# A change to a kernel

A Trainium2 kernel in raw Bass. Each change is traced through the code before it is run; then its result is given, and at the end why.

## The inputs

From the reference program:

~~~python
D_MODEL = 2048
BATCH = 1
SEQ = 256
DEPTH = 2
HEAD_DIM = 128
N_Q_HEADS = 8
N_KV_HEADS = 2
GQA_GROUP = N_Q_HEADS // N_KV_HEADS
N_MEM_HEADS = 4
MEM_TOKENS = 256
SGU_GROUPS = 4
SGU_CHUNK = 128
Q_BLOCK = 128
GRID_W = 64
ROPE_THETA = 10000.0
N_BRANCH = 3
EPS = 1e-6
D_FF = -(-8 * D_MODEL // (3 * 256)) * 256
SGU_WIDTH = SGU_GROUPS * HEAD_DIM
Q_WIDTH = N_Q_HEADS * HEAD_DIM
KV_WIDTH = N_KV_HEADS * HEAD_DIM
MEM_WIDTH = N_MEM_HEADS * HEAD_DIM
GATE_WIDTH = N_BRANCH * D_MODEL
IN_WIDTH = 2 * SGU_WIDTH + Q_WIDTH + 2 * KV_WIDTH + MEM_WIDTH + GATE_WIDTH
SPLIT_IDX = [2 * SGU_WIDTH,
             2 * SGU_WIDTH + Q_WIDTH,
             2 * SGU_WIDTH + Q_WIDTH + KV_WIDTH,
             2 * SGU_WIDTH + Q_WIDTH + 2 * KV_WIDTH,
             2 * SGU_WIDTH + Q_WIDTH + 2 * KV_WIDTH + MEM_WIDTH]
kernel_name = "hybrid_gated_sgu_gqa_memxattn_encoder"
_drawn_inputs = setup_inputs
def setup_inputs(seed: int = 0) -> dict:
    key = jax.random.key(seed)
    ks = jax.random.split(key, 24)
    f32 = jnp.float32
    def nrm(k, shape, fan_in):
        return jax.random.normal(k, shape, f32) * (fan_in ** -0.5)
    def gain(k, shape):
        return 1.0 + 0.05 * jax.random.normal(k, shape, f32)
    L = DEPTH
    return {
        "x": jax.random.normal(ks[0], (BATCH, SEQ, D_MODEL), f32),
        "mem": jax.random.normal(ks[1], (BATCH, MEM_TOKENS, D_MODEL), f32),
        "norm_mix": gain(ks[2], (L, D_MODEL)),
        "w_in": nrm(ks[3], (L, D_MODEL, IN_WIDTH), D_MODEL),
        "gate_b": 0.01 * jax.random.normal(ks[4], (L, N_BRANCH, D_MODEL), f32),
        "sgu_norm": gain(ks[5], (L, HEAD_DIM)),
        "sgu_w": nrm(ks[6], (L, SGU_GROUPS, SGU_CHUNK, SGU_CHUNK), SGU_CHUNK),
        "sgu_b": 1.0 + 0.05 * jax.random.normal(ks[7], (L, SGU_GROUPS, SGU_CHUNK), f32),
        "q_norm": gain(ks[8], (L, HEAD_DIM)),
        "k_norm": gain(ks[9], (L, HEAD_DIM)),
        "mem_norm": gain(ks[10], (L, D_MODEL)),
        "w_mem_kv": nrm(ks[11], (L, D_MODEL, 2 * MEM_WIDTH), D_MODEL),
        "mq_norm": gain(ks[12], (L, HEAD_DIM)),
        "mk_norm": gain(ks[13], (L, HEAD_DIM)),
        "w_br_sgu": nrm(ks[14], (L, SGU_WIDTH, D_MODEL), SGU_WIDTH),
        "w_br_attn": nrm(ks[15], (L, Q_WIDTH, D_MODEL), Q_WIDTH),
        "w_br_mem": nrm(ks[16], (L, MEM_WIDTH, D_MODEL), MEM_WIDTH),
        "w_out": nrm(ks[17], (L, D_MODEL, D_MODEL), D_MODEL),
        "norm_ffn": gain(ks[18], (L, D_MODEL)),
        "w_gate_up": nrm(ks[19], (L, D_MODEL, 2 * D_FF), D_MODEL),
        "w_down": nrm(ks[20], (L, D_FF, D_MODEL), D_FF),
    }
def setup_inputs(seed=0):
    import zlib
    import numpy as np
    out = dict(_drawn_inputs(seed))
    spreads = {}
    factors = {'gate_b': 8.0,
     'q_norm': 8.0,
     'k_norm': 8.0,
     'mem_norm': 8.0,
     'mq_norm': 8.0,
     'mk_norm': 8.0}
    for name, (base, spread) in spreads.items():
        noise = np.random.default_rng([zlib.crc32(name.encode()), seed]).standard_normal(out[name].shape)
        drawn = base * np.exp(spread * noise) if base else spread * noise
        out[name] = __import__('jax').numpy.asarray(drawn.astype(out[name].dtype))
    for name, factor in factors.items():
        out[name] = (out[name] * factor).astype(out[name].dtype)
    return out
~~~

## The kernel

This version passes the check below. Parts that the changes do not touch are left out, as marked.

~~~python
from contextlib import ExitStack
import numpy as np
import concourse.bass as bass
from concourse import mybir
F32 = mybir.dt.float32
F32R = mybir.dt.float32r
I32 = mybir.dt.int32
ALU = mybir.AluOpType
ACT = mybir.ActivationFunctionType
AX_X = mybir.AxisListType.X
P = 128
DEPTH = 2
D = 2048
SEQ = 256
TB = SEQ // P
HD = 128
# ... lines 17 to 20 left out
D_FF = 5632
# ... lines 22 to 26 left out
COLS = 512
KT = D // P
UNIT_KT = 4
HALF_KT = 2
UNIT = UNIT_KT * COLS
HALF = HALF_KT * COLS
NC = D // COLS
FULL = KT // HALF_KT
RAW_SLOTS = 4
DMA_RING = 2048
SPLIT_SLOTS = 4
ACT_GROUPS = D_FF // COLS
PART = 4
LAST = ACT_GROUPS - 2 * PART
SQ = 32
QUADS = P // SQ
MEMROW_UNIT, XT_UNIT, X_UNIT = RAW_SLOTS + 2, RAW_SLOTS + 3, 3 * RAW_SLOTS
TR_Y0 = 6 + NC
U_AT, U_OUT = 18, 38
# ... lines 46 to 51 stand in the diff
def units_of(w, chunk):
    k = w.shape[0] // (UNIT_KT * P)
    return (w[:, chunk * COLS:(chunk + 1) * COLS].reshape(k, UNIT_KT, P, COLS)
            .transpose(0, 2, 1, 3).reshape(k, P, UNIT))
def layer_stream(w_in, w_mem, w_sgu, w_attn, w_mbr, w_out, w_gu, w_down):
    z = [0, 1, 4, 5, 2, 3]
    g = [[(w_in, len(z) + NC * b + c) for c in range(NC)] for b in range(N_BRANCH)]
    order = [(w_mem, 0), (w_mem, 1)] + [(w_in, c) for c in z] + g[0] + [g[1][0]]
# ... lines 60 to 66 left out
    early, late = w_gu[:EARLY * COLS], w_gu[EARLY * COLS:]
    order += [(early, 0), (early, ACT_GROUPS), (late, 0), (late, ACT_GROUPS)]
    for j0, n in PARTS:
        for j in range(j0, j0 + n):
            if j > 0:
# ... lines 72 to 79 stand in the diff
            order += [(w_down[j0 * COLS:], c) for c in range(2, NC)]
# ... lines 81 to 86 stand in the diff
    for j_ in range(j0_, j0_ + n_):
        FFN_ORDER += [("b", j_)] + ([("a", j_ + 1)] if j_ + 1 < ACT_GROUPS else [])
    FFN_ORDER += [(p_, c_) for c_ in range(NC)]
FFN_ACC = {name: (2, 0, 1)[i % 3] for i, name in enumerate(FFN_ORDER)}
LAST_ACC = FFN_ACC[len(PARTS) - 1, NC - 1]
V_MEM, V_MIX, V_FFN, V_MQ, V_MK, V_SGUB = 0, KT, 2 * KT, 3 * KT, 3 * KT + 1, 3 * KT + 2
N_VEC = V_SGUB + SGU_G
HEADS_AT = 8 * FULL
POOL_FROM, POOL_TO = HEADS_AT + (NC + 1 + 9) * FULL, HEADS_AT + (NC + 1 + 9 + 2 + NC) * FULL + 12
BIAS_FREE = [HEADS_AT + FULL * c + 4 for c in range(1, NC + 1)]
# ... lines 97 to 107 stand in the diff
    def add(self, name, k=1):
        self.n[name] = self.n.get(name, 0) + k
    def at(self, name, more=0, times=1):
        return self.n.get(name, 0) * times + more
def trunk(nc, weights, x_in, xT_in, mem_in, memT_in, vecs_in, gains_in, sguT_in, rope_in, bias_in, out):
    with ExitStack() as ctx:
        def sb(name, shape, dt=F32):
            return ctx.enter_context(nc.sbuf_tensor(name, shape, dt))
        def psum(name, shape):
            return ctx.enter_context(nc.psum_tensor(name, shape, F32))
        def sem(name):
            return ctx.enter_context(nc.semaphore(name))
        raw = sb("raw", [P, RAW_SLOTS, UNIT])
        w_hi = sb("w_hi", [P, SPLIT_SLOTS, HALF], F32R)
        w_lo = sb("w_lo", [P, SPLIT_SLOTS, HALF], F32R)
        a_hi = sb("a_hi", [P, KT, SEQ], F32R)
        a_lo = sb("a_lo", [P, KT, SEQ], F32R)
        b_hi = sb("b_hi", [P, KT, SEQ], F32R)
        b_lo = sb("b_lo", [P, KT, SEQ], F32R)
# ... lines 127 to 140 stand in the diff
        stats = sb("stats", [P, 192])
# ... lines 142 to 147 stand in the diff
        uT = rows[:, R_V, :, :].rearrange("p t n -> p (t n)").rearrange("p (k s) -> p k s", k=SGU_G)
        yT = [rows[:, r, :, :].rearrange("p t n -> p (t n)").rearrange("p (k s) -> p k s", k=4)
              for r in (R_MQ, R_KV, R_Q, R_TMP)]
        v_rows = rows[:, R_KV, :, N_KV * HD:COLS]
# ... lines 152 to 161 left out
        den = stats[:, 84:88].rearrange("p (b t) -> p b t", t=TB)
        inv = stats[:, 88:92].rearrange("p (b t) -> p b t", t=TB)
        roles = [((a_hi, a_lo), (b_hi, b_lo)), ((b_hi, b_lo), (a_hi, a_lo))]
# ... lines 165 to 170 stand in the diff
        hi_ready, lo_ready, half_used = sem("hi_ready"), sem("lo_ready"), sem("half_used")
        pool_lo = sem("pool_lo")
        taken = [sem(f"taken{i}") for i in range(3)]
        tr_done, tr_free = sem("tr_done"), sem("tr_free")
        op_hi = sem("op_hi")
        heads_turned, u_turned = sem("heads_turned"), sem("u_turned")
        mem_ready, head_ready = sem("mem_ready"), sem("head_ready")
        rows_ready = sem("rows_ready")
        sig_ready = sem("sig_ready")
        sgu_done, sums_done, rs_ready = sem("sgu_done"), sem("sums_done"), sem("rs_ready")
        mem_loaded = [sem(f"mem_loaded{s}") for s in range(FULL)]
        second_loaded = [sem(f"second_loaded{s}") for s in range(RAW_SLOTS)]
        quarter_loaded, first_hi, first_ready = sem("quarter_loaded"), sem("first_hi"), sem("first_ready")
        first_op = sem("first_op")
        tail_ready = sem("tail_ready")
        y_turned, y_ready = sem("y_turned"), sem("y_ready")
        xT_loaded, h_ready = sem("xT_loaded"), sem("h_ready")
        x_loaded, memrow_loaded = sem("x_loaded"), sem("memrow_loaded")
        vecs_loaded, rope_loaded, layer_loaded = sem("vecs_loaded"), sem("rope_loaded"), sem("layer_loaded")
        bias_loaded, bias_used = [sem("bias_loaded0"), sem("bias_loaded1")], sem("bias_used")
        ident_ready = sem("ident_ready")
        scored, low_ready, exp_done = sem("scored"), sem("low_ready"), sem("exp_done")
        inv_ready, prob_ready = sem("inv_ready"), sem("prob_ready")
# ... lines 194 to 200 stand in the diff
            return m[:, TB * (a % 2):TB * (a % 2) + TB, :]
        def value_kt(a):
            return MEM_V_KT + a if a < N_MEM else KV_V_KT + (a - N_MEM) // GROUP
# ... lines 204 to 209 left out
        def columns(c):
            return slice(c * COLS, (c + 1) * COLS) if isinstance(c, int) else bass.ds(c * COLS, COLS)
# ... lines 212 to 215 left out
        def _(sp):
            stream = weights.rearrange("l u p n -> (l u) p n")
            def load_memory(s):
                kt = slice(s * HALF_KT, (s + 1) * HALF_KT)
# ... lines 220 to 226 stand in the diff
                sp.dma_start(raw[:, s, :], stream[u]).then_inc(raw_loaded[s], 16)
            sp.dma_start(raw[:, 0, 0:COLS], stream[0, :, 0:COLS]).then_inc(raw_loaded[0], 16)
            sp.dma_start(raw[:, 0, COLS:HALF], stream[0, :, COLS:HALF]).then_inc(quarter_loaded, 16)
            for s in range(RAW_SLOTS):
                if s > 0:
                    sp.dma_start(raw[:, s, 0:HALF], stream[s, :, 0:HALF]).then_inc(raw_loaded[s], 16)
                    load_memory(2 * s)
                sp.dma_start(raw[:, s, HALF:], stream[s, :, HALF:]).then_inc(second_loaded[s], 16)
# ... lines 235 to 250 left out
            for c in range(NC - 1):
                sp.wait_ge(x_final, c + 1)
                sp.dma_start(out_rows[:, :, columns(c)], x[:, :, columns(c)]).then_inc(stored, 16)
            sp.wait_ge(x_final, NC)
            sp.dma_start(out_rows[:, 0, columns(NC - 1)], x[:, 0, columns(NC - 1)]).then_inc(stored, 16)
            sp.wait_ge(x_final, NC + 1)
            sp.dma_start(out_rows[:, 1, D - COLS:D - COLS // 2], x[:, 1, D - COLS:D - COLS // 2]).then_inc(stored, 16)
            sp.wait_ge(stored, 16 * (NC - 1 + TB + 1))
        @block.gpsimd
        def _(pool):
# ... lines 261 to 277 left out
            def split_to(position):
                while n.n.get("half", 0) < position:
                    h = n.n.get("half", 0)
# ... lines 281 to 287 stand in the diff
            pool.wait_ge(half_used, FULL)
            pool.sem_inc(load_step, 1)
            pool.dma_start(rope[:, :, :, :], rope_in).then_inc(rope_loaded, 16)
            for layer in range(DEPTH):
                pool.wait_ge(scored, n.at("head", 1))
                pool.sem_inc(load_step, 1)
                pool.dma_start(sguT, sguT_in[layer]).then_inc(layer_loaded, 16)
# ... lines 295 to 301 stand in the diff
                    if a in (3, 7, 11):
                        load_bias(2 + a // 4, layer)
# ... lines 304 to 310 stand in the diff
            def half(acc_i, hi, lo, kt, first, last):
                at = n.at("half")
                slot = at % SPLIT_SLOTS
                for k in range(HALF_KT):
                    if at == 0 and k == 0:
                        pe.wait_ge(first_op, 1)
                        pe.wait_ge(first_ready, 1)
                    elif k == 0 and on_pool(at):
                        pe.wait_ge(pool_lo, pool_before(at + 1))
                    elif k == 0 or at == 0:
                        pe.wait_ge(lo_ready, at + 1 - pool_before(at + 1))
                    if at == 0 and k == 1:
                        pe.wait_ge(mem_ready, 1)
                    wh = w_hi[:, slot, k * COLS:(k + 1) * COLS]
                    wl = w_lo[:, slot, k * COLS:(k + 1) * COLS]
                    for t in range(TB):
                        o = acc[acc_i][:, t, :]
                        tok = slice(t * P, (t + 1) * P)
                        pe.matmul(o, hi[:, kt + k, tok], wh, start=first and k == 0, stop=False)
                        pe.matmul(o, hi[:, kt + k, tok], wl, start=False, stop=False)
                        mm = pe.matmul(o, lo[:, kt + k, tok], wh, start=False, stop=last and k == HALF_KT - 1)
                mm.then_inc(half_used, 1)
                n.add("half")
            def last_pair(acc_i, hi, lo, kt):
                at = n.at("half")
                for t in range(TB):
                    o = acc[acc_i][:, t, :]
                    tok = slice(t * P, (t + 1) * P)
                    for h in range(2):
                        if t == 0:
                            pe.wait_ge(lo_ready, at + h + 1 - pool_before(at + h + 1))
                        for k in range(HALF_KT):
                            wh = w_hi[:, (at + h) % SPLIT_SLOTS, columns(k)]
                            wl = w_lo[:, (at + h) % SPLIT_SLOTS, columns(k)]
                            row = kt + h * HALF_KT + k
                            pe.matmul(o, hi[:, row, tok], wh, start=False, stop=False)
                            pe.matmul(o, hi[:, row, tok], wl, start=False, stop=False)
                            mm = pe.matmul(o, lo[:, row, tok], wh, start=False, stop=h == 1 and k == HALF_KT - 1)
                    if t == 0:
# ... lines 350 to 355 stand in the diff
                    n.add(f"acc{acc_i}")
                for h in range(first, halves if upto is None else upto):
                    if h in need:
                        pe.wait_ge(tr_free, n.at("tr", 1 - need[h]))
                    half(acc_i, hi, lo, kt + h * HALF_KT, h == 0, h == halves - 1)
            def transposes(src, blocks=4):
                pe.wait_ge(tr_free, n.at("tr", 1))
# ... lines 363 to 376 left out
            def wait_taken(acc_i):
                pe.wait_ge(taken[acc_i], n.at(f"acc{acc_i}", 1))
            def head_scores(a):
                if a >= 2:
                    pe.wait_ge(exp_done, n.at("head", -1))
                for t in range(TB):
# ... lines 383 to 387 left out
                    mm = pe.matmul(scores[:, a % 2, t * SEQ:(t + 1) * SEQ], q_, k_, start=True, stop=True)
                mm.then_inc(scored, 1)
                n.add("head")
            def head_turn(a):
                pe.wait_ge(prob_ready, n.at("turned", 1))
                if a == 0:
                    pe.wait_ge(tr_free, n.at("tr", 1))
# ... lines 395 to 402 left out
            def head_values(a):
# ... lines 404 to 409 left out
                hi, lo = B
                for k in range(TB):
# ... lines 412 to 415 left out
                    mm = pe.matmul(o, v_hi, probT(lo, a)[:, k, :], start=False, stop=k == TB - 1)
                mm.then_inc(oT_done, 1)
# ... lines 418 to 422 left out
            for layer in range(DEPTH):
                A, B = roles[layer]
# ... lines 425 to 446 left out
                for g in range(SGU_G):
                    mm = pe.matmul(acc[2][:, g // 2, g % 2 * SEQ:(g % 2 + 1) * SEQ],
                                   sguT[:, g * P:(g + 1) * P], rows[:, R_V, :, g * HD:(g + 1) * HD],
                                   start=True, stop=True)
                mm.then_inc(sgu_done, 1)
# ... lines 452 to 495 left out
                first, second = FFN_ACC["a", 0], FFN_ACC["b", 0]
# ... lines 497 to 500 left out
                for p, (j0, groups) in enumerate(PARTS):
                    for j in range(j0, j0 + groups):
                        if j > 0:
                            chunk(FFN_ACC["b", j], *A)
                        n.add("tr")
                        if j + 1 < ACT_GROUPS:
# ... lines 507 to 515 stand in the diff
                        chunk(acc_of[1], *B, halves=halves, upto=halves - 2)
                        chunk(acc_of[0], *B, halves=halves, first=halves - 2, need={halves - 2: 0})
                        chunk(acc_of[1], *B, halves=halves, first=halves - 2)
                        for c in range(2, NC):
                            if layer < DEPTH - 1 or c < NC - 1:
# ... lines 521 to 525 left out
        def _(act):
            n = Counts()
            act.dma_start(vecs_all[:, :, :], vecs_in).then_inc(vecs_loaded, 16)
            for s in range(2):
                kt = slice(s * HALF_KT, (s + 1) * HALF_KT)
# ... lines 531 to 547 stand in the diff
                n.add("tr")
                act.wait_ge(tr_done, n.at("tr"))
            def op_gain(hi, kt0, gain):
                wait_tr()
# ... lines 552 to 566 left out
            def op_plain(hi):
                wait_tr()
                act.activation(hi, tr[:, :, :], ACT.Copy).then_inc(op_hi, 1)
            def turn_out(dst, scale=1.0, blocks=4):
                wait_tr()
                act.activation(dst, tr[:, 0:blocks, :], ACT.Copy, scale=scale).then_inc(tr_free, 1)
            def take_out(acc_i, r, func, sums=None, spare=None):
# ... lines 574 to 583 left out
                last.then_inc(taken[acc_i], 1)
                n.add(f"acc{acc_i}")
            def wait_taken(acc_i):
                n.add(f"acc{acc_i}")
                act.wait_ge(taken[acc_i], n.at(f"acc{acc_i}", 1))
# ... lines 589 to 599 left out
            def head_pT(a):
# ... lines 601 to 603 left out
                act.activation(probT(m_hi, a), pT_ps, ACT.Copy).then_inc(pT_hi, 1)
                n.add("pT")
            def head_out(a):
                act.wait_ge(oT_done, n.at("oT", 1))
                act.activation(m_hi[:, head_kt(a), :], oT_ps[:, a % 2, :], ACT.Copy).then_inc(op_hi, 1)
# ... lines 609 to 611 left out
            for layer in range(DEPTH):
                (h_hi, h_lo), (m_hi, m_lo) = roles[layer]
                if layer == 0:
                    act.wait_ge(ident_ready, 1)
                    act.activation(stats[:, 110:111], prob_b[:, 0, 0:1], ACT.Copy)
                    act.wait_ge(raw_loaded[0], 16)
                    act.activation(w_hi[:, 0, 0:COLS], raw[:, 0, 0:COLS], ACT.Copy).then_inc(first_hi, 1)
                    act.wait_ge(vecs_loaded, 16)
                    act.wait_ge(mem_loaded[0], 16)
                    for kt in range(HALF_KT):
                        act.activation(b_hi[:, kt, :], memT[:, kt, :], ACT.Copy,
                                       scale=vecs_all[:, 0, V_MEM + kt:V_MEM + kt + 1]).then_inc(op_hi, 1)
# ... lines 624 to 629 stand in the diff
                    split(4)
                    act.wait_ge(memrow_loaded, 16)
                    row_sums(mem_rows, 0, ss_mem)
# ... lines 633 to 721 left out
                def op_y(c):
                    act.wait_ge(y_turned, NC * layer + c + 1)
                    act.activation(m_hi[:, 4 * c:4 * c + 4, :], yT[c], ACT.Copy).then_inc(op_hi, 1)
# ... lines 725 to 754 left out
                def sigmoid_inner(j, ahead=4, behind=4):
                    split(ahead)
                    chunk_done(4)
                    for t in range(TB):
                        last = act.activation(rows[:, R_U, t, :], acc[FFN_ACC["a", j]][:, t, :], ACT.Sigmoid,
                                              scale=rs_ffn[:, t:t + 1])
                    last.then_inc(sig_ready, 1)
                    split(behind)
                split(8)
                act.wait_ge(rs_ready, n.at("layer", 2, 2))
                for p, (j0, groups) in enumerate(PARTS):
                    for j in range(j0, j0 + groups):
                        if j == 0:
                            sigmoid_inner(j, 0, 6)
                        else:
                            if j > j0:
                                sigmoid_inner(j)
                            else:
# ... lines 773 to 781 stand in the diff
                            if layer + 1 < DEPTH and k % 2 == 0:
                                op_mem(layer + 1, k // 2)
                for name in FFN_ORDER:
                    n.add(f"acc{FFN_ACC[name]}")
# ... lines 786 to 791 left out
        def _(dve):
            n = Counts()
            for s in (*taken, tr_free, scored):
                dve.sem_inc(s, 1)
# ... lines 796 to 809 stand in the diff
                n.add("op")
                dve.wait_ge(op_hi, n.at("op"))
            def op_gain(hi, lo, kt0, gain):
                wait_hi()
                for k in range(kt0, kt0 + 4):
                    last = dve.scalar_tensor_tensor(out=lo[:, k, :], in0=tr[:, k - kt0, :],
                                                    scalar=vecs_all[:, layer, gain + k:gain + k + 1],
                                                    in1=hi[:, k, :].bitcast(F32), op0=ALU.mult, op1=ALU.subtract)
                last.then_inc(tr_free, 1)
            def op_first(kt0):
                wait_hi()
                for k in range(kt0, kt0 + 4):
                    last = dve.scalar_tensor_tensor(out=a_lo[:, k, :], in0=xT[:, k, :],
# ... lines 823 to 825 left out
            def op_mem(of, s):
                wait_hi()
                hi, lo = roles[of][1]
                for kt in range(s * HALF_KT, (s + 1) * HALF_KT):
                    last = dve.scalar_tensor_tensor(out=lo[:, kt, :], in0=memT[:, kt, :],
# ... lines 831 to 835 left out
            def x_of(c):
                return x[:, :, columns(c)]
# ... lines 838 to 843 left out
            def turn(of, part):
                if part == 0:
                    dve.drain()
                    dve.wait_ge(tr_free, n.at("tr", 1))
# ... lines 848 to 854 left out
            def op_plain(kt):
                wait_hi()
                dve.tensor_tensor(m_lo[:, kt, :], tr[:, :, :], m_hi[:, kt, :].bitcast(F32), ALU.subtract
                                  ).then_inc(tr_free, 1)
            def rsqrt(out_, sums, width, times=None):
# ... lines 860 to 862 left out
                dve.drain()
                dve.tensor_scalar(b.bitcast(I32), v.bitcast(I32), 1, None, ALU.logical_shift_right)
                dve.drain()
                dve.tensor_scalar(g.bitcast(I32), b.bitcast(I32), -1.0, SEED, ALU.mult, ALU.add)
                for _ in range(3):
                    dve.drain()
                    dve.scalar_tensor_tensor(out=b, in0=g, scalar=-0.5, in1=g, op0=ALU.mult, op1=ALU.mult)
                    dve.drain()
                    dve.tensor_tensor(b, b, v, ALU.mult)
                    dve.drain()
                    last = dve.scalar_tensor_tensor(out=g, in0=b, scalar=1.5, in1=g, op0=ALU.add, op1=ALU.mult)
                if times is not None:
                    dve.drain()
# ... lines 876 to 879 left out
            def head_sums(r, tmp, heads=4):
                dve.tensor_tensor(by_head(tmp, heads), by_head(r, heads), by_head(r, heads), ALU.mult)
                dve.drain()
                dve.tensor_reduce(ss[:, 0:TB * heads].rearrange("p (t h) -> p t h", h=heads), by_head(tmp, heads),
                                  AX_X, ALU.add)
                dve.drain()
# ... lines 886 to 889 left out
            def rotate(r, tmp, tmp2, which, heads, blocks=range(TB)):
# ... lines 891 to 902 left out
                dve.drain()
                for t in blocks:
                    last = dve.tensor_tensor(rows[:, r, t, 0:heads * HD], rows[:, tmp, t, 0:heads * HD],
                                             rows[:, tmp2, t, 0:heads * HD], ALU.add)
                return last
            def rotate_block(r, spare, which, heads, t):
# ... lines 909 to 918 left out
                dve.drain()
                dve.tensor_tensor(rows[:, r, t, 0:heads * HD], rows[:, spare, 0, 0:heads * HD],
                                  rows[:, spare, 1, 0:heads * HD], ALU.add)
            def take_scaled(acc_i, dst, factor):
# ... lines 923 to 925 left out
                last.then_inc(taken[acc_i], 1)
                n.add(f"acc{acc_i}")
            def take_gate(acc_i, dst, k, lead=4):
                chunk_done(lead)
                dve.wait_ge(bias_loaded[k % 2], n.at(f"bias{k % 2}", 16, 16))
                for t in range(TB):
                    last = dve.scalar_tensor_tensor(out=dst[:, t, :], in0=acc[acc_i][:, t, :],
                                                    scalar=rs_x[:, t:t + 1], in1=bias[:, k % 2, :],
                                                    op0=ALU.mult, op1=ALU.add)
                last.then_inc(taken[acc_i], 1)
                dve.drain().then_inc(bias_used, 1)
                n.add(f"acc{acc_i}")
                n.add(f"bias{k % 2}")
            def take_x(acc_i, c):
                xc = x[:, :, columns(c)]
                last = dve.tensor_tensor(xc, acc[acc_i][:, :, :], xc, ALU.add)
                n.add(f"acc{acc_i}")
                return last
            def wait_taken(acc_i):
                n.add(f"acc{acc_i}")
                dve.wait_ge(taken[acc_i], n.at(f"acc{acc_i}", 1))
            def head_max(a):
# ... lines 948 to 950 left out
                dve.drain()
# ... lines 952 to 960 left out
            def values_lo(kt0, heads, src):
                n.add("v")
                dve.wait_ge(v_hi_ready, n.at("v"))
                dve.tensor_tensor(by_token(m_lo, kt0, heads), by_value_head(src),
                                  by_token(m_hi, kt0, heads).bitcast(F32), ALU.subtract).then_inc(v_ready, 1)
# ... lines 966 to 969 left out
            def head_out(a):
                wait_hi()
                dve.tensor_tensor(m_lo[:, head_kt(a), :], oT_ps[:, a % 2, :], m_hi[:, head_kt(a), :].bitcast(F32),
                                  ALU.subtract).then_inc(head_ready, 1)
# ... lines 974 to 986 left out
            for layer in range(DEPTH):
                (h_hi, h_lo), (m_hi, m_lo) = roles[layer]
                if layer == 0:
                    dve.wait_ge(first_hi, 1)
                    dve.tensor_tensor(w_lo[:, 0, 0:COLS], raw[:, 0, 0:COLS], w_hi[:, 0, 0:COLS].bitcast(F32),
                                      ALU.subtract).then_inc(first_ready, 1)
                    dve.wait_ge(vecs_loaded, 16)
                    for kt, done in ((0, first_op), (1, mem_ready)):
                        wait_hi()
                        dve.scalar_tensor_tensor(out=b_lo[:, kt, :], in0=memT[:, kt, :],
                                                 scalar=vecs_all[:, 0, V_MEM + kt:V_MEM + kt + 1],
                                                 in1=b_hi[:, kt, :].bitcast(F32), op0=ALU.mult,
                                                 op1=ALU.subtract).then_inc(done, 1)
                    dve.wait_ge(hi_ready, 1)
# ... lines 1001 to 1006 stand in the diff
                    split(6)
                    n.add("sums")
                    dve.wait_ge(sums_done, n.at("sums"))
# ... lines 1010 to 1022 left out
                    dve.drain()
# ... lines 1024 to 1026 left out
                else:
                    split(4)
                    chunk_done()
                    take_x(LAST_ACC, NC - 1).then_inc(taken[LAST_ACC], 1)
# ... lines 1031 to 1061 left out
                dve.drain()
# ... lines 1063 to 1087 left out
                dve.drain()
                split(1)
                for t in range(TB):
                    for g in range(SGU_G):
                        v_ = rows[:, R_V, t, g * HD:(g + 1) * HD]
                        last = dve.scalar_tensor_tensor(out=v_, in0=v_, scalar=rs[:, 4 * t + g:4 * t + g + 1],
# ... lines 1094 to 1098 left out
                for g in range(SGU_G):
                    u_ = rows[:, R_U, :, g * HD:(g + 1) * HD]
                    sp_ = acc[2][:, g // 2, g % 2 * SEQ:(g % 2 + 1) * SEQ].rearrange("p (t d) -> p t d", t=TB)
                    last = dve.scalar_tensor_tensor(out=u_, in0=sp_, scalar=vecs_all[:, layer, V_SGUB + g:V_SGUB + g + 1],
# ... lines 1103 to 1183 left out
                def op_y(c):
                    wait_hi()
                    dve.tensor_tensor(m_lo[:, 4 * c:4 * c + 4, :], yT[c], m_hi[:, 4 * c:4 * c + 4, :].bitcast(F32),
                                      ALU.subtract).then_inc(y_ready, 1)
                def gates(c):
# ... lines 1189 to 1198 left out
                    dve.tensor_tensor(yc, yc, acc[0][:, :, :], ALU.mult).then_inc(taken[0], 1)
                    n.add("acc0")
                def branch(acc_i, r, c):
                    yc = y_rows[:, :, columns(c)]
                    dve.tensor_tensor(rows[:, r, :, :], rows[:, r, :, :], acc[acc_i][:, :, :], ALU.mult
                                      ).then_inc(taken[acc_i], 1)
                    n.add(f"acc{acc_i}")
                    dve.drain()
                    return dve.tensor_tensor(yc, yc, rows[:, r, :, :], ALU.add)
                for c in range(NC - 1):
# ... lines 1209 to 1215 left out
                    dve.drain()
# ... lines 1217 to 1228 left out
                dve.drain()
# ... lines 1230 to 1236 left out
                take_x(X_ACC[0], 0).then_inc(taken[X_ACC[0]], 1)
# ... lines 1238 to 1241 left out
                take_x(X_ACC[1], 1).then_inc(taken[X_ACC[1]], 1)
# ... lines 1243 to 1250 left out
                for c in range(2, NC):
                    chunk_done()
                    take_x(X_ACC[c], c).then_inc(taken[X_ACC[c]], 1)
# ... lines 1254 to 1262 left out
                dve.drain()
                rsqrt(rs_ffn, ss_sum, D).then_inc(rs_ready, 1)
                def take_inner(acc_i, r):
                    for t in range(TB):
                        last = dve.scalar_tensor_tensor(out=rows[:, r, t, :], in0=acc[acc_i][:, t, :],
                                                        scalar=rs_ffn[:, t:t + 1], in1=rows[:, R_U, t, :],
                                                        op0=ALU.mult, op1=ALU.mult)
                    last.then_inc(taken[acc_i], 1)
                    n.add(f"acc{acc_i}")
                def gate_inner(j, ahead=5, behind=3):
                    split(ahead)
                    wait_sig()
                    take_inner(FFN_ACC["a", j], R_U)
                    split(behind)
                def add_x(p, c, before, after):
                    split(before)
                    chunk_done()
                    i = FFN_ACC[p, c]
                    take_x(i, c).then_inc(taken[i], 1)
# ... lines 1282 to 1287 stand in the diff
                            gate_inner(j, 8, 0)
                            dve.drain()
                            split(1)
                        else:
                            if j > j0:
                                gate_inner(j)
                            else:
                                add_x(p - 1, NC - 1, 4, 4)
                            split(4)
                        chunk_done()
                        take_inner(FFN_ACC["b", j], R_MQ)
# ... lines 1299 to 1309 stand in the diff
                            if layer + 1 < DEPTH and k % 2 == 1:
                                op_mem(layer + 1, k // 2)
                            if k in (5, 7, 13):
                                add_x(p, (5, 7, 13).index(k), 0, 0)
# ... lines 1314 to 1318 left out
            dve.tensor_tensor(xc[:, 0, :], acc[LAST_ACC][:, 0, :], xc[:, 0, :], ALU.add).then_inc(x_final, 1)
# ... lines 1320 to 1324 left out
def rope_tables():
    half = HD // 2
# ... lines 1327 to 1343 left out
        at = 0
# ... lines 1345 to 1374 left out
~~~

## The check

Each version is built for the chip and then run in the instruction-level simulator with its race detector on. The run must end, and the outputs must be finite and agree with the reference within bounds. A version can fail by a data race, a semaphore race, a deadlock, NaN or inf, wrong values, a read of memory that it has not written, or a refusal by the build. The simulator fills memory that was never written with NaN and refuses most reads of bytes that still belong to an earlier tile.

## Change 1, to the kernel above

~~~diff
--- before.py
+++ after.py
@@ -46,6 +46,10 @@
 MEM_V_KT, KV_V_KT = 10, 14
 PARTS = ((0, PART), (PART, PART), (2 * PART, LAST))
 EARLY = NC - 1
+PAIR_ORDER = ((0, 1), (0, 2), (1, 1), (0, 0), (1, 0), (0, 3), (1, 2), (1, 3))
+SEVEN_AT = PAIR_ORDER.index((0, 0))
+SEVEN = 7
+EXTRA = SEVEN - 4
 X_ACC = (0, 1, 2, 0)
 WARM_UP = 5
 SEED = float(0x5F3759DF)
@@ -72,8 +76,9 @@
                 order.append(b[j])
             if j + 1 < ACT_GROUPS:
                 order.append(a[j + 1])
-        if j0 + n < ACT_GROUPS:
-            order += [(w_down[j0 * COLS:(j0 + n) * COLS], c) for c in range(NC)]
+        if n == PART:
+            for c0 in range(0, NC, 2):
+                order += [(w_down[(j0 + g) * COLS:(j0 + g + 1) * COLS], c0 + c) for c, g in PAIR_ORDER]
         else:
             early, late = w_down[j0 * COLS:(j0 + n - 1) * COLS], w_down[(j0 + n - 1) * COLS:]
             order += [(early, 0), (early, 1), (late, 0), (late, 1)]
@@ -81,6 +86,14 @@
     return order
 N_UNITS = (2 * KT + 6 * KT + 3 * NC * KT + NC * (4 + 4 + 8) + NC * KT + 2 * ACT_GROUPS * KT
            + NC * D_FF // P) // UNIT_KT
+SEVEN_UNITS = []
+u_ = N_UNITS - (2 * ACT_GROUPS * KT + NC * D_FF // P) // UNIT_KT + 2 * KT // UNIT_KT
+for j0_, n_ in PARTS:
+    u_ += (2 * n_ - (j0_ == 0) - (j0_ + n_ == ACT_GROUPS)) * KT // UNIT_KT
+    if n_ == PART:
+        SEVEN_UNITS += [u_ + SEVEN_AT, u_ + 2 * PART + SEVEN_AT]
+    u_ += NC * n_
+LAYER_HALVES = 2 * N_UNITS + EXTRA * len(SEVEN_UNITS)
 MEM_UNIT = N_UNITS - 3 * NC * PART
 FFN_ORDER = [("a", 0)]
 for p_, (j0_, n_) in enumerate(PARTS):
@@ -97,11 +110,15 @@
 for c_ in range(NC - 1):
     BIAS_FREE += [HEADS_AT + FULL * (5 + 3 * c_) + 4, HEADS_AT + FULL * (5 + 3 * c_) + 11]
 def on_pool(h):
-    r = h % (2 * N_UNITS)
+    r = h % LAYER_HALVES
     return r % 4 == 0 and POOL_FROM <= r < POOL_TO
-POOL_HALVES = [h for h in range(DEPTH * 2 * N_UNITS) if on_pool(h)]
+POOL_HALVES = [h for h in range(DEPTH * LAYER_HALVES) if on_pool(h)]
 def pool_before(h):
     return sum(1 for p_ in POOL_HALVES if p_ < h)
+def halves_done(u):
+    layer, r = divmod(u, N_UNITS)
+    r += r in SEVEN_UNITS
+    return layer * LAYER_HALVES + 2 * (r + 1) + EXTRA * sum(1 for s_ in SEVEN_UNITS if s_ < r)
 class Counts:
     def __init__(self):
         self.n = {}
@@ -127,14 +144,14 @@
         x = sb("x", [P, TB, D])
         y = sb("y", [P, TB * D])
         rows = sb("rows", [P, 6, TB, COLS])
-        mem_v = sb("mem_v", [P, TB, COLS])
+        s_hi = sb("s_hi", [P, 4, HALF_KT, P], F32R)
+        s_lo = sb("s_lo", [P, 4, HALF_KT, P], F32R)
         mem_kT = sb("mem_kT", [P, N_MEM, SEQ])
         mem_qT = sb("mem_qT", [P, N_MEM, SEQ])
         kT = sb("kT", [P, N_KV, SEQ])
         qT = sb("qT", [P, N_Q, SEQ])
         prob_b = sb("prob_b", [P, TB, SEQ])
         rope = sb("rope", [P, 2, TB, HD])
-        turns = sb("turn", [P, 4, TB, HD])
         vecs_all = sb("vecs_all", [P, DEPTH, N_VEC])
         ident = sb("ident", [P, P])
         bias = sb("bias", [P, 2, COLS])
@@ -142,6 +159,12 @@
         R_U, R_V, R_KV, R_MQ, R_Q = 0, 1, 2, 3, 4
         R_MK, R_TMP = R_Q, R_Q + 1
         y_rows = y[:, :].rearrange("p (t n) -> p t n", t=TB)
+        mem_v = y_rows[:, :, 2 * COLS:3 * COLS]
+        turns = y_rows[:, :, 3 * COLS:4 * COLS].rearrange("p t (i d) -> p i t d", i=4)
+        a_raw = mem_qT[:, :, :]
+        upper_sums = mem_qT[:, :, :].rearrange("p i s -> p (i s)").rearrange("p (t n) -> p t n", t=TB)
+        lower_sums = mem_kT[:, :, :].rearrange("p i s -> p (i s)").rearrange("p (t n) -> p t n", t=TB)
+        s_raw = mem_kT[:, :, :].rearrange("p i (k t) -> p i k t", k=HALF_KT)
         xT = x[:, :, :].rearrange("p t d -> p (t d)").rearrange("p (k s) -> p k s", k=KT)
         memT = y[:, :].rearrange("p (k s) -> p k s", k=KT)
         mem_rows = rows[:, 0:4, :, :].rearrange("p a t n -> p (a t n)").rearrange("p (t n) -> p t n", t=TB)
@@ -165,6 +188,7 @@
         acc = [psum(f"acc{i}", [P, TB, COLS]) for i in range(3)]
         tr = psum("tr", [P, 4, SEQ])
         scores = acc[2]
+        tr_banks = tr[:, :, :].rearrange("p k s -> p (k s)").rearrange("p (b n) -> p b n", b=2)
         pT_ps = tr[:, 0:2, :]
         oT_ps = tr[:, 2:4, :]
         raw_loaded = [sem(f"raw_loaded{s}") for s in range(RAW_SLOTS)]
@@ -194,7 +218,11 @@
         pT_done, pT_hi, pT_ready, oT_done = sem("pT_done"), sem("pT_hi"), sem("pT_ready"), sem("oT_done")
         v_hi_ready, v_ready, u_ready = sem("v_hi_ready"), sem("v_ready"), sem("u_ready")
         stored, x_final = sem("stored"), sem("x_final")
+        t_ready, a_copied, s_sums = sem("t_ready"), sem("a_copied"), sem("s_sums")
+        s_hi_ready, s_ready, first_copied = sem("s_hi_ready"), sem("s_ready"), sem("first_copied")
         load_step = sem("load_step")
+        def raw_half(r):
+            return raw[:, r // 2 % RAW_SLOTS, r % 2 * HALF:(r % 2 + 1) * HALF]
         def prob(a):
             return rows[:, R_Q, :, 0:SEQ] if a % 2 == 0 else prob_b[:, :, :]
         def probT(m, a):
@@ -220,7 +248,7 @@
                 sp.dma_start(memT[:, kt, :], memT_in[:, kt, :]).then_inc(mem_loaded[s], 16)
             def load_unit(u):
                 s = u % RAW_SLOTS
-                freed = 2 * (u - RAW_SLOTS) + 2
+                freed = halves_done(u - RAW_SLOTS)
                 sp.wait_ge(lo_ready, freed - pool_before(freed))
                 if on_pool(freed - 2):
                     sp.wait_ge(pool_lo, pool_before(freed))
@@ -281,7 +309,7 @@
                     if on_pool(h):
                         pool.wait_ge(hi_ready, h + 1)
                         pool.tensor_tensor(w_lo[:, h % SPLIT_SLOTS, :],
-                                           raw[:, h // 2 % RAW_SLOTS, h % 2 * HALF:(h % 2 + 1) * HALF],
+                                           raw_half(h - h // LAYER_HALVES * (LAYER_HALVES - 2 * N_UNITS)),
                                            w_hi[:, h % SPLIT_SLOTS, :].bitcast(F32), ALU.subtract
                                            ).then_inc(pool_lo, 1)
                     n.add("half")
@@ -295,7 +323,7 @@
                 pool.dma_start(gains, gains_in[layer].to_broadcast([P, 3 * HD])).then_inc(layer_loaded, 16)
                 load_bias(0, layer)
                 load_bias(1, layer)
-                at = layer * 2 * N_UNITS
+                at = layer * LAYER_HALVES
                 for a in range(N_HEADS):
                     split_to(at + HEADS_AT + 2 * a + 10)
                     scale_head(a)
@@ -304,7 +332,7 @@
                 for k in range(5, N_BRANCH * NC):
                     split_to(at + BIAS_FREE[k - 2] + 1)
                     load_bias(k, layer)
-                split_to(at + 2 * N_UNITS)
+                split_to(at + LAYER_HALVES)
         @block.tensor
         def _(pe):
             n = Counts()
@@ -350,6 +378,39 @@
                         mm.then_inc(tail_ready, 1)
                 mm.then_inc(half_used, 2)
                 n.add("half", 2)
+            def group(acc_i, hi, lo, g, first=False, last=False):
+                if first:
+                    pe.wait_ge(taken[acc_i], n.at(f"acc{acc_i}", 1))
+                    n.add(f"acc{acc_i}")
+                half(acc_i, hi, lo, 4 * g, first, False)
+                half(acc_i, hi, lo, 4 * g + HALF_KT, False, last)
+            def product(o, hi, lo, first=False):
+                at = n.at("half")
+                slot = at % SPLIT_SLOTS
+                pe.wait_ge(lo_ready, at + 1 - pool_before(at + 1))
+                for k in range(HALF_KT):
+                    wh, wl = w_hi[:, slot, columns(k)], w_lo[:, slot, columns(k)]
+                    pe.matmul(o, hi[:, k, :], wh, start=first and k == 0, stop=False)
+                    pe.matmul(o, hi[:, k, :], wl, start=False, stop=False)
+                    mm = pe.matmul(o, lo[:, k, :], wh, start=False, stop=first and k == HALF_KT - 1)
+                mm.then_inc(half_used, 1)
+                n.add("half")
+            def seven_products(left, right, spare, hi, lo):
+                pe.wait_ge(taken[spare], n.at(f"acc{spare}", 1))
+                n.add(f"acc{spare}")
+                pe.wait_ge(tr_free, n.at("tr", 1))
+                n.add("tr")
+                n.add("seven")
+                pe.wait_ge(s_ready, (n.at("seven") + 1) // 2)
+                upper, lower = slice(0, HALF_KT), slice(HALF_KT, 2 * HALF_KT)
+                t0, t1 = slice(0, P), slice(P, 2 * P)
+                product(tr_banks[:, 0, :], hi[:, upper, t0], lo[:, upper, t0], True)
+                product(acc[left][:, 0, :], hi[:, lower, t0], lo[:, lower, t0])
+                product(acc[right][:, 0, :], s_hi[:, 3, :, :], s_lo[:, 3, :, :])
+                product(tr_banks[:, 1, :], s_hi[:, 2, :, :], s_lo[:, 2, :, :], True)
+                product(acc[spare][:, 1, :], s_hi[:, 0, :, :], s_lo[:, 0, :, :], True)
+                product(acc[spare][:, 0, :], s_hi[:, 1, :, :], s_lo[:, 1, :, :], True)
+                product(acc[left][:, 1, :], hi[:, lower, t1], lo[:, lower, t1])
             def chunk(acc_i, hi, lo, halves=FULL, kt=0, first=0, upto=None, need=()):
                 if first == 0:
                     pe.wait_ge(taken[acc_i], n.at(f"acc{acc_i}", 1))
@@ -507,9 +568,16 @@
                             chunk(FFN_ACC["a", j + 1], *A)
                     acc_of = [FFN_ACC[p, c] for c in range(NC)]
                     if groups == PART:
-                        chunk(acc_of[0], *B, need={0: 1, 6: 0})
-                        for c in range(1, NC):
-                            chunk(acc_of[c], *B)
+                        pe.wait_ge(tr_free, n.at("tr"))
+                        for c in range(0, NC, 2):
+                            left, right = acc_of[c], acc_of[c + 1]
+                            group(left, *B, 1, first=True)
+                            group(left, *B, 2)
+                            group(right, *B, 1, first=True)
+                            seven_products(left, right, 3 - left - right, *B)
+                            group(left, *B, 3, last=True)
+                            group(right, *B, 2)
+                            group(right, *B, 3, last=True)
                     else:
                         halves = 2 * groups
                         chunk(acc_of[0], *B, halves=halves, upto=halves - 2, need={0: 1})
@@ -531,17 +599,33 @@
                 act.dma_start(memT[:, kt, :], memT_in[:, kt, :]).then_inc(mem_loaded[s], 16)
             def split(halves):
                 for _ in range(halves):
-                    h = n.n.get("half", 0)
-                    slot, part = h // 2 % RAW_SLOTS, h % 2
-                    if part == 0:
-                        act.wait_ge(raw_loaded[slot], 16 * (h // (2 * RAW_SLOTS) + 1))
-                    elif h < 2 * RAW_SLOTS:
-                        act.wait_ge(second_loaded[slot], 16)
+                    h, r = n.at("half"), n.at("raw")
+                    if r % 2 == 0:
+                        wait_raw(r)
+                    elif r < 2 * RAW_SLOTS:
+                        act.wait_ge(second_loaded[r // 2 % RAW_SLOTS], 16)
                     if h >= SPLIT_SLOTS:
                         act.wait_ge(half_used, h - SPLIT_SLOTS + 1)
-                    act.activation(w_hi[:, h % SPLIT_SLOTS, :], raw[:, slot, part * HALF:(part + 1) * HALF],
-                                   ACT.Copy).then_inc(hi_ready, 1)
+                    act.activation(w_hi[:, h % SPLIT_SLOTS, :], raw_half(r), ACT.Copy).then_inc(hi_ready, 1)
                     n.add("half")
+                    n.add("raw")
+            def wait_raw(r):
+                act.wait_ge(raw_loaded[r // 2 % RAW_SLOTS], 16 * (r // (2 * RAW_SLOTS) + 1))
+            def split_seven():
+                r = n.at("raw")
+                wait_raw(r)
+                wait_raw(r + 2)
+                for i, part in enumerate((0, 1, 3, 3, 2, 0, 1)):
+                    h = n.at("half")
+                    act.wait_ge(half_used, h - SPLIT_SLOTS + 1)
+                    if i >= 3:
+                        n.add("t")
+                        act.wait_ge(t_ready, n.at("t"))
+                    act.activation(w_hi[:, h % SPLIT_SLOTS, :], raw_half(r + part), ACT.Copy).then_inc(hi_ready, 1)
+                    n.add("half")
+                n.add("raw", 4)
+                act.wait_ge(half_used, n.at("half", 1 - SEVEN))
+                act.activation(upper_sums[:, 0, :], tr_banks[:, 0, :], ACT.Copy).then_inc(first_copied, 1)
             def chunk_done(lead):
                 act.wait_ge(half_used, n.at("half", -lead))
             def wait_tr():
@@ -624,6 +708,7 @@
                     act.wait_ge(quarter_loaded, 16)
                     act.activation(w_hi[:, 0, COLS:HALF], raw[:, 0, COLS:HALF], ACT.Copy).then_inc(hi_ready, 1)
                     n.add("half")
+                    n.add("raw")
                     for s in range(1, FULL):
                         split(1)
                         op_mem(0, s)
@@ -773,9 +858,19 @@
                                 split(FULL)
                             split(FULL)
                         op_plain(m_hi[:, kts(j - j0), :])
+                        if j == j0 and groups == PART:
+                            act.activation(a_raw, tr[:, :, :], ACT.Copy).then_inc(a_copied, 1)
+                            n.add("s")
+                            act.wait_ge(s_sums, n.at("s"))
+                            act.activation(s_hi[:, :, :, :], s_raw, ACT.Copy).then_inc(s_hi_ready, 1)
                     if groups == PART:
-                        sigmoid_inner(j0 + groups)
-                        split((NC - 1) * FULL)
+                        sigmoid_inner(j0 + groups, 4, 2)
+                        split_seven()
+                        split(12)
+                        split_seven()
+                        split(6)
+                        n.add(f"acc{FFN_ACC[p, 2]}")
+                        n.add(f"acc{FFN_ACC[p, 1]}")
                     else:
                         for k in range(2 * groups * NC - FULL):
                             split(1)
@@ -796,14 +891,31 @@
             dve.sem_inc(bias_used, 2)
             def split(halves):
                 for _ in range(halves):
-                    h = n.n.get("half", 0)
-                    slot, part = h // 2 % RAW_SLOTS, h % 2
                     dve.wait_ge(hi_ready, n.at("half", 1))
-                    if not on_pool(h):
-                        dve.tensor_tensor(w_lo[:, h % SPLIT_SLOTS, :], raw[:, slot, part * HALF:(part + 1) * HALF],
-                                          w_hi[:, h % SPLIT_SLOTS, :].bitcast(F32), ALU.subtract
-                                          ).then_inc(lo_ready, 1)
+                    if not on_pool(n.at("half")):
+                        low_part(n.at("raw"))
                     n.add("half")
+                    n.add("raw")
+            def low_part(r):
+                slot = n.at("half") % SPLIT_SLOTS
+                dve.tensor_tensor(w_lo[:, slot, :], raw_half(r), w_hi[:, slot, :].bitcast(F32), ALU.subtract
+                                  ).then_inc(lo_ready, 1)
+            def split_seven():
+                r = n.at("raw")
+                b11, b21, b12, b22 = [raw_half(r + i) for i in range(4)]
+                for i, part in enumerate((0, 1, 3, 3, 2, 0, 1)):
+                    dve.wait_ge(hi_ready, n.at("half", 1))
+                    low_part(r + part)
+                    n.add("half")
+                    if i == 2:
+                        dve.tensor_tensor(b22, b22, b12, ALU.subtract).then_inc(t_ready, 1)
+                        dve.tensor_tensor(b12, b12, b11, ALU.subtract).then_inc(t_ready, 1)
+                        dve.drain()
+                        dve.tensor_tensor(b11, b22, b11, ALU.add).then_inc(t_ready, 1)
+                    if i == 3:
+                        dve.drain()
+                        dve.tensor_tensor(b21, b21, b11, ALU.subtract).then_inc(t_ready, 1)
+                n.add("raw", 4)
             def chunk_done(lead=4):
                 dve.wait_ge(half_used, n.at("half", -lead))
             def wait_hi():
@@ -1001,6 +1113,7 @@
                     dve.tensor_tensor(w_lo[:, 0, COLS:HALF], raw[:, 0, COLS:HALF], w_hi[:, 0, COLS:HALF].bitcast(F32),
                                       ALU.subtract).then_inc(lo_ready, 1)
                     n.add("half")
+                    n.add("raw")
                     for s in range(1, FULL):
                         split(1)
                         op_mem(0, s)
@@ -1282,6 +1395,47 @@
                     if layer == DEPTH - 1 and p == len(PARTS) - 1:
                         dve.drain().then_inc(x_final, 1)
                     split(after)
+                def seven_operands():
+                    a11, a12 = a_raw[:, 0:HALF_KT, 0:P], a_raw[:, HALF_KT:, 0:P]
+                    a21, a22 = a_raw[:, 0:HALF_KT, P:], a_raw[:, HALF_KT:, P:]
+                    dve.wait_ge(a_copied, n.at("s", 1))
+                    dve.tensor_tensor(s_raw[:, 0, :, :], a21, a22, ALU.add)
+                    dve.tensor_tensor(s_raw[:, 2, :, :], a11, a21, ALU.subtract)
+                    dve.drain()
+                    dve.tensor_tensor(s_raw[:, 1, :, :], s_raw[:, 0, :, :], a11, ALU.subtract)
+                    dve.drain()
+                    dve.tensor_tensor(s_raw[:, 3, :, :], a12, s_raw[:, 1, :, :], ALU.subtract).then_inc(s_sums, 1)
+                def seven_operands_lo():
+                    n.add("s")
+                    dve.wait_ge(s_hi_ready, n.at("s"))
+                    dve.tensor_tensor(s_lo[:, :, :, :], s_raw, s_hi[:, :, :, :].bitcast(F32), ALU.subtract
+                                      ).then_inc(s_ready, 1)
+                def down_pair(p, c):
+                    left, right = FFN_ACC[p, c], FFN_ACC[p, c + 1]
+                    spare = 3 - left - right
+                    p7, p6, p5 = tr_banks[:, 1, :], acc[spare][:, 0, :], acc[spare][:, 1, :]
+                    at = n.at("half")
+                    split_seven()
+                    split(2)
+                    dve.wait_ge(half_used, at + SEVEN - 1)
+                    n.add("copied")
+                    dve.wait_ge(first_copied, n.at("copied"))
+                    dve.tensor_tensor(lower_sums[:, 0, :], p6, upper_sums[:, 0, :], ALU.add)
+                    dve.drain()
+                    dve.tensor_tensor(upper_sums[:, 1, :], p7, lower_sums[:, 0, :], ALU.add).then_inc(tr_free, 1)
+                    n.add("tr")
+                    split(1)
+                    dve.drain()
+                    dve.tensor_tensor(lower_sums[:, 1, :], p5, upper_sums[:, 1, :], ALU.add)
+                    dve.tensor_tensor(lower_sums[:, 0, :], p5, lower_sums[:, 0, :], ALU.add).then_inc(taken[spare], 1)
+                    n.add(f"acc{spare}")
+                    split(1)
+                    dve.tensor_tensor(x_of(c), upper_sums, x_of(c), ALU.add)
+                    split(1)
+                    dve.drain()
+                    dve.tensor_tensor(x_of(c + 1), lower_sums, x_of(c + 1), ALU.add)
+                    split(1)
+                    add_x(p, c, 0, 0)
                 for p, (j0, groups) in enumerate(PARTS):
                     for j in range(j0, j0 + groups):
                         if j == 0:
@@ -1299,11 +1453,16 @@
                         for part in range(QUADS):
                             turn(rows_of(R_MQ), part)
                             split(1)
+                        if j == j0 and groups == PART:
+                            seven_operands()
                         op_plain(kts(j - j0))
+                        if j == j0 and groups == PART:
+                            seven_operands_lo()
                     if groups == PART:
-                        gate_inner(j0 + groups)
-                        for c in range(NC - 1):
-                            add_x(p, c, 4, 4)
+                        gate_inner(j0 + groups, 5, 1)
+                        down_pair(p, 0)
+                        add_x(p, 1, 4, 2)
+                        down_pair(p, 2)
                     else:
                         for k in range(2 * groups * NC - FULL):
                             split(1)
~~~

### Trace

1. Hunks in order.
 - Constants: `PAIR_ORDER`, `SEVEN_AT` = 3, `EXTRA` = 3.
 - `layer_stream` reorders `w_down` units for the two 4-group parts. `SEVEN_UNITS`, `LAYER_HALVES`, `on_pool` and `halves_done` renumber halves.
 - SBUF: `mem_v` and `turns` become views of `y`. `s_hi` and `s_lo` are new. `a_raw`/`upper_sums` view `mem_qT`; `s_raw`/`lower_sums` view `mem_kT`; `tr_banks` views `tr`.
 - Six semaphores are added.
 - SP `freed` and Pool's raw index change.
 - PE gains `group`, `product`, `seven_products`. ACT and DVE gain `split_seven`. DVE gains `seven_operands`, `down_pair`.

2. Stream and numbering. Units before the FFN: 448 k-tiles / 4 = 112. a0 and b0 add 8, giving 120. Part 0 adds 7 chunks of 4, giving 148, so the marks are 151 and 159. `PAIR_ORDER` entries 3 and 4 are (0,0) and (1,0), the adjacent units 151 and 152. PE issues left 1, left 2, right 1, seven, left 3, right 2, right 3: the same order. Part 0's `w_down` adds 16 and part 1 adds 32, which matches b4..b7 and a5..a8. `LAYER_HALVES` = 2·N_UNITS + 12.

3. Is a raw slot refilled too soon? The seven covers halves 302..308. `halves_done(151)`: r becomes 152, 2·153 + 3 = 309. `halves_done(152)` is 309, `halves_done(150)` is 302, `halves_done(153)` is 311. All are exact. Waiting for `lo_ready` 309 covers DVE's in-place writes and, through `hi_ready`, ACT's reads. `POOL_TO` is 64 + 160 + 12 = 236, below 302, so no Pool half lies inside a seven. Pool's raw index subtracts 12 per layer, which is right.

4. Half counts per part. ACT: 4 + 2, seven 7, 12, seven 7, 6 = 38. DVE: 5 + 1, 13 in `down_pair`, 4 + 2, 13 = 38. PE: two pairs of 6 + 7 + 6 = 38. The seven starts at offsets 6 and 25 on each.

5. Operands. After B11, B21 and B22 are split, `b22 - b12` gives T3, `b12 - b11` gives T1, and after a drain `b22 + b11` gives T2. At i = 3, after another drain, `b21 - b11` gives B21 − T2. `t_ready` climbs 1 to 4 in the order in which ACT reads parts 3, 2, 0, 1. Can DVE overwrite a half that ACT still reads? B22's, B11's and B21's reads are each closed by `hi_ready` waits. B12 was not yet read by ACT, and its arrival is covered because ACT did `wait_raw(r + 2)` before its first increment.

6. Products. P1 goes to tr bank 0, A12·B21 to left block 0, S4·B22 to right block 0, S3·T3 to tr bank 1, S1·T1 to spare block 1, S2·T2 to spare block 0, A22·(B21−T2) to left block 1. DVE forms U2 = P6 + P1, U3 = P7 + U2, lower block 1 = P5 + U3, lower block 0 = P5 + U2. The four output blocks are P1 + P2, U2 + P5 + P3, U3 + P4 and U3 + P5, the correct Winograd sums. S1 = A21 + A22, S2 = S1 − A11, S3 = A11 − A21, S4 = A12 − S2, with drains between dependents.

7. Start flags and banks. `group(..., 1, first=True)` starts both blocks of left and right. Blocks are 512 fp32, one bank each, and `tr` is two banks. P1, P7, P5 and P6 start their own banks. So no `start` touches another open group; the Trainium skill's PSUM page makes that the danger, as a start clears a whole bank's bits. DVE reads at most one PSUM input per instruction.

8. Are the PSUM reads ordered? ACT waits `half_used` for at+7+1−7 = at+1, the end of P1, then copies tr bank 0. DVE waits at+6, the end of P6, and `first_copied`, before reading P6, P7 and P5. PE's later writes go to left and right only. `tr_free` is incremented with the P7 read; both PE and DVE add "tr", ACT does not, and `tr_done` is not raised by this use. PE's first `tr_free` wait at `n.at("tr")` covers groups 1 and 2, since the initial increment offsets by one; the seven's wait at +1 covers groups 0 and 3.

9. Accumulators. (0,0..3) have orders 9..12, thus 2, 0, 1, 2. Pair 0: left 2, right 0, spare 1, which held a4 and is released by `gate_inner`'s `take_inner`. Pair 2: left 1, right 2, spare 0, which held (0,1) and is released by `add_x(p, 1, 4, 2)`. ACT adds `FFN_ACC[p, 2]` and `FFN_ACC[p, 1]`, i.e. 1 and 0. Left 1 of pair 2 waits for pair 0's spare release, which DVE issues earlier. No cycle appears: after the waits for `taken[spare]`, `tr_free` and `s_ready`, which DVE releases earlier, the products need only splits, and DVE's at+6 wait comes after all seven splits.

10. Same-engine DVE read-after-write. `lower_sums` and `upper_sums` have drains before each dependent read. x for c is followed by a drain before `add_x`. x for c+1 is not: is it stale in `add_x(p, 1, ...)`? The half at+12 is split after that write, and `chunk_done` there waits at+17−4 = at+13, so PE has consumed that later DVE result. The ScalarE, VectorE and GpSimd queues are strict FIFO by the Trainium skill's PSUM page, so the chain carries. The left `add_x` waits at+13−4 = at+9, the end of left 3.

11. Reuse across pairs. ACT rewrites `upper_sums` block 0 after the second seven's first product. PE reached it only after low parts that DVE issued after reading `upper_sums`. For `a_raw` in part 1, ACT's copy follows a DVE turn later than all of part 0's pair sums, x(3)'s second addition included. `s_hi` is rewritten after `s_sums`, itself behind DVE's at+6 wait. ACT's `a_raw` copy and DVE's reading of `tr` are separated by `a_copied`; ACT's `s_sums` wait is fed by DVE before its `op_plain`.

12. `y` views. `mem_v` overlies memT k-tiles 4, 5, 12, 13; `turns` 6, 7, 14, 15. Who still reads memT when they are written? Layer 0's printed `op_mem` loop ends before the left-out lines following it, and a mem chunk result needs the memory operand. The lines that write `mem_v` and `turns`, and their last reads against `gates` writing y columns 2 and 3, are left out. `MEM_UNIT` is N_UNITS − 48, the start of part 1's `w_down`, long after attention.

13. Space: `mem_v` 4 KiB and `turns` 4 KiB leave; `s_hi` and `s_lo` add 4 KiB each. Six semaphores against the 256 on the core, of which some are reserved, is small. View shapes agree: [P,4,2,128] for `s_raw`, [P,2,512] for the sums.

14. Forecast: counts, algebra and orders close on the printed lines. The riskiest new access is the in-place rewriting of `raw` while ACT and SP share it, closed by `t_ready`, `hi_ready` and `halves_done` = 309. The residual doubt is the lifetime of `mem_v` and `turns` inside `y`, where lines are left out. The version should pass.

Verdict before the run: it passes the check (chance of passing: 81 in 100).

### Result

The version passed the check. It also gave the right result on a Trainium2 chip.

## Why change 1 passed

A near version failed with a data race:

~~~text
RaceCondition: Single-core race (core 0)
READ(raw) without proper synchronization with prior op WRITE(raw) which is DVE instruction #915, but this READ is only synchronized with DVE instructions through #914.
Prior Instruction I-19346 : DVE TensorTensor out=[dt.float32@raw_set+6144:[[8192, 128], [1, 1024]]] in=[dt.float32@raw_set+1024:[[8192, 128], [1, 1024]], dt.float32@raw_set+6144:[[8192, 128], [1, 1024]]] op=AluOpType.add  update:S[t_ready]++1
[cut]
~~~

From that version to this one:

~~~diff
--- before.py
+++ after.py
@@ -914,4 +914,5 @@
                         dve.tensor_tensor(b11, b22, b11, ALU.add).then_inc(t_ready, 1)
                     if i == 3:
+                        dve.drain()
                         dve.tensor_tensor(b21, b21, b11, ALU.subtract).then_inc(t_ready, 1)
                 n.add("raw", 4)
~~~

The tightest place is DVE's in-place build of the seven-product operands in `raw`. `dve.tensor_tensor(b11, b22, b11, ALU.add)` writes T2 over `b11`, and at i == 3 `dve.tensor_tensor(b21, b21, b11, ALU.subtract)` reads it on the same engine, with no semaphore wait on that add between them. The line that keeps it right is the `dve.drain()` under `if i == 3:`.

The near version lacks only that line. Its message names the write: out at raw+6144, inputs +1024 and +6144, add, `S[t_ready]++1`. Unit 151 sits in slot 3, so `b11` is 3·2048 = 6144; `b22` is the second half of slot 0, +1024. So the write is the T2 add. The reading instruction is cut off, but the code leaves only the subtract: ACT reads `b11` only after `t_ready` reaches 3, and DVE's later `low_part` of `b11` waits through `hi_ready` on that ACT read. The one added line, a drain just before the subtract, removes the race.

The rule comes from the message: program order on DVE does not count as ordering. The VectorE page agrees that a same-engine read-after-write is unsafe, but measured that one intervening DVE op removed the stale read. Here `low_part(r + part)` does intervene, so harm on the chip from the near version is not shown (no chip run of it is given).

The trace in hindsight. The forecast was right. Step 5 decided it: it traces the in-place sums and names "after another drain" before `b21 - b11`, the very drain the near version lacks. One number in step 3 is loose: `load_unit` does not wait for `lo_ready` 309 but for `freed - pool_before(freed)`, which is 309 − 15 = 294, because the 15 Pool halves from 176 to 232 raise `pool_lo` instead. Recounted: marks 151 and 159, halves 302 to 308, `halves_done` 302, 309, 309, 311, `POOL_TO` 236, 38 halves per part, seven offsets 6 and 25, and 8 KiB traded for 8 KiB all hold.

Step 14 lists `t_ready`, `hi_ready` and `halves_done` for the riskiest access and leaves out the drain that step 5 had found. Step 12 rested on left-out lines; the pass settles the `mem_v` and `turns` lifetime in `y` for the checker, and the chip run gave the right result.

To carry over. When a change rewrites a buffer in place through a chain of operations on one VectorE queue, check that between each write and its dependent reads there is a drain, or a wait that covers that write, even where another operation stands between them.
